# A change to a kernel

A Trainium2 kernel in raw Bass. Each change is traced through the code before it is run; then its result is given, and at the end why.

## The inputs

From the reference program:

~~~python
D_MODEL = 1024
BATCH = 1
SEQ = 1024
DEPTH = 1
CTX_LEN = 256
GRID_W = 64
D_MIX = D_MODEL
D_GMLP = D_MIX // 2
G_A = 4
GA_DIM = D_GMLP // G_A
CHUNK_A = 2 * GRID_W
D_MLSTM = D_MIX - D_GMLP
H_B = 4
HV = D_MLSTM // H_B
HK = HV // 2
D_QK = H_B * HK
CONV_W = 3
CHUNK_B = 128
N_GATES = 4 * H_B
D_IN = 2 * D_GMLP + 2 * D_QK + 2 * D_MLSTM + N_GATES
D_FF = 4 * D_MODEL
ALPHA = (2 * DEPTH) ** 0.25
BETA = (8 * DEPTH) ** -0.25
LN_EPS = 1e-5
_first_inputs = first_inputs
_narrow_inputs = first_inputs
DEPTH_2 = 2
HEAD_DIM = 64
ROT_DIM = HEAD_DIM // 4
ROPE_THETA = 500000.0
BLOCK = 128
NORM_EPS = 1e-6
RWKV_HEADS = 6
RWKV_WIDTH = RWKV_HEADS * HEAD_DIM
DECAY_RANK = 64
ICL_RANK = 64
GN_EPS = 64e-5
DECAY_SCALE = math.exp(-0.5)
DSA_HEADS = 4
DSA_WIDTH = DSA_HEADS * HEAD_DIM
IDX_HEADS = 8
IDX_DIM = 32
IDX_ROT_DIM = IDX_DIM // 4
DSA_TOPK = 256
DIL_WINDOWS = (128, 512, 2048)
DIL_RATES = (1, 4, 16)
DIL_GROUPS = 3
DIL_HEADS_PER_GROUP = 2
PLE_DIM = 256
def setup_inputs(seed=0):
    out = dict(first_inputs(seed))
    for name, value in second_inputs(seed + 1).items():
        if name != "x":
            out[name + "_2"] = value
    return out
def setup_inputs(seed=0):
    import zlib
    import numpy as np
    out = dict(_drawn_inputs(seed))
    spreads = {}
    factors = {'norm_g_2': 8.0,
     'rwkv_w_up_2': 200.0,
     'rwkv_a0_2': 8.0,
     'rwkv_a_up_2': 4.734,
     'rwkv_k_k_2': 200.0,
     'rwkv_k_a_2': 8.0,
     'rwkv_r_k_2': 5.496,
     'rwkv_ln_g_2': 200.0,
     'rwkv_ln_b_2': 200.0,
     'ple_norm_g_2': 200.0,
     'p_2': 57.995,
     'rwkv_w0_2': 39.774,
     'ple_w_gate_2': 64.0,
     'ple_w_proj_2': 58.278}
    for name, (base, spread) in spreads.items():
        noise = np.random.default_rng([zlib.crc32(name.encode()), seed]).standard_normal(out[name].shape)
        drawn = base * np.exp(spread * noise) if base else spread * noise
        out[name] = __import__('jax').numpy.asarray(drawn.astype(out[name].dtype))
    for name, factor in factors.items():
        out[name] = (out[name] * factor).astype(out[name].dtype)
    return out
~~~

## The kernel

This version passes the check below. Parts that the changes do not touch are left out, as marked.

~~~python
from collections import Counter
from contextlib import ExitStack
import math
import numpy as np
from itertools import chain, islice
import concourse.bass as bass
from concourse import mybir
F32 = mybir.dt.float32
U8 = mybir.dt.uint8
BF16 = mybir.dt.bfloat16
ALU = mybir.AluOpType
ACT = mybir.ActivationFunctionType
X = mybir.AxisListType.X
P = 128
D = 1024
KC = D // P
SEQ = 1024
CTX = 256
NT = SEQ // P
NTC = CTX // P
DMA = 16
# ... lines 22 to 33 left out
START = 0
ROOM = 10368
def carve(room, at, shape):
    n = math.prod(shape)
    v = room[:, at:at + n]
    names = "abcdef"[:len(shape)]
    if len(shape) == 1:
        return v
    return v.rearrange(f"p ({' '.join(names)}) -> p {' '.join(names)}", **dict(zip(names, shape)))
# ... lines 43 to 51 left out
    def sb(self, name, shape, dt=F32):
        return self.stack.enter_context(self.nc.sbuf_tensor(f"{self.name}_{name}", shape, dt))
    def ps(self, name, shape, dt=F32):
        return self.stack.enter_context(self.nc.psum_tensor(f"{self.name}_{name}", shape, dt))
    def sem(self, name):
        s = self.stack.enter_context(self.nc.semaphore(f"{self.name}_{name}"))
        self.sems.append(s)
        return s
# ... lines 60 to 73 left out
        self.eng, self.sem, self.base, self.k, self.n = eng, sem, trip * per_trip, 0, per_trip
# ... lines 75 to 93 left out
def bc_mid(ap, n):
    return ap.unsqueeze(1).to_broadcast([ap.shape[0], n, ap.shape[1]])
# ... lines 96 to 101 left out
def front(nc, A, hT, hC, W):
    NA, NCH, G = NT + NTC, 4, 4
    HK = KC // 2
    with Phase(nc, "front") as ph:
        ident = ph.sb("ident", [P, P])
# ... lines 107 to 114 left out
        acc = ph.ps("acc", [P, 2, COL])
# ... lines 116 to 118 left out
        (cond_in, const_in, bias_in, padded, cond_silu, step, ada_made, part_out, cols_made, mod_ready, var_ready, sd_ready, normed, turned, placed) = (
            ph.sem(n) for n in names.split())
# ... lines 121 to 129 left out
        with ph.block() as block:
# ... lines 131 to 162 left out
                def s(ins):
                    count[0] += 1
                    ins.then_inc(step, 1)
                    dve.wait_ge(step, START + count[0])
# ... lines 167 to 213 left out
            def _(act):
                def root(n):
# ... lines 216 to 268 left out
def tiles(ap, cols):
    return ap[:, cols].rearrange("(t p) n -> p t n", p=P)
# ... lines 271 to 274 left out
def mlstm_in(nc, A, S, hT, hC, WO):
    NJ, NA = 2 * H_B, NT + NTC
# ... lines 277 to 280 left out
    CHUNKS = ZIN_CHUNKS
# ... lines 282 to 292 left out
    with Phase(nc, "zin") as ph:
        wt, w_in = WO["wt"], WO["w_in"]
        ident, ones = ph.sb("ident", [P, P]), ph.sb("ones", [P, P])
# ... lines 296 to 300 left out
        ot = ph.sb("ot", [P, 4, COL])
        zero = ph.sb("zero", [8, IN2 // 8])
        gt, lf, lg = (ph.sb(n, [P, NA, 16]) for n in ("gt", "lf", "lg"))
# ... lines 304 to 307 left out
        acc = ph.ps("acc", [P, 2, COL])
# ... lines 309 to 328 left out
        with ph.block() as block:
# ... lines 330 to 495 left out
            def _(act):
# ... lines 497 to 523 left out
                def keys(j):
# ... lines 525 to 572 left out
            def _(dve):
                count = [0]
                def s(ins):
                    count[0] += 1
                    ins.then_inc(step, 1)
                    dve.wait_ge(step, START + count[0])
# ... lines 579 to 615 left out
                def masked(j):
# ... lines 617 to 692 left out
def mid_buffers(ph, F):
    M = {"ident": ph.sb("ident", [P, P]), "wsT": ph.sb("wsT", [P, G_A, P]), "bs": ph.sb("bs", [P, G_A]), "rows": ph.sb("rows", [P, 3, 512]),
# ... lines 695 to 701 left out
    at = ROW_LAT + MID_ORDER[n] * P
    sp.dma_start(M["uv"][n % 3], S["z1"][at:at + P, 0:1024].rearrange("p (a n) -> p a n", a=2)).then_inc(M["z_in"][n % 3], DMA)
def mid_load_o(sp, S, M, n):
    at = ROW_LAT + MID_ORDER[n] * P
# ... lines 706 to 712 left out
def mlstm_chain(nc, A, S, M, F, hT, wt):
# ... lines 714 to 718 left out
    with Phase(nc, "chain") as ph:
# ... lines 720 to 731 left out
        ot = ph.sb("ot", [P, 3, COL])
        inter = ph.ps("inter", [P, 3, 2, COL])
        acc = ph.ps("acc", [P, 2, COL])
# ... lines 735 to 740 left out
        with ph.block() as block:
# ... lines 742 to 807 left out
                def s(ins):
                    count[0] += 1
                    ins.then_inc(step, 1)
                    dve.wait_ge(step, START + count[0])
# ... lines 812 to 903 left out
            def _(pe):
# ... lines 905 to 914 left out
                rounds = late()
# ... lines 916 to 939 left out
def mid(nc, A, S, ph, W, M, F, hT, Z):
    row = lambda q: S["mod"][0, q * D:(q + 1) * D]
    NG = G_A
    ident, wsT, bs, rows, big, scale, shift, H, const_in = (M[n] for n in "ident wsT bs rows big scale shift H const_in".split())
# ... lines 944 to 959 left out
    gstep, mstep, dstep, scale_ready, o_ready, var0, sd0, nb0, vn_scaled, hs_scaled, vn_ready, mixed_ready, y_ready = (
        ph.sem(n) for n in names)
    names = "turned taken_a taken_v wo_made summed var1 sd1 nb1 scaled1 x1_ready var2 sd2r nbr2 xn_ready".split()
    turned, taken_a, taken_v, wo_made, summed, var1, sd1, nb1, scaled1, x1_ready, var2, sd2r, nbr2, xn_ready = (ph.sem(n) for n in names)
# ... lines 964 to 973 left out
    with ph.block() as block:
# ... lines 975 to 1006 left out
            def s(ins):
                count[0] += 1
                ins.then_inc(gstep, 1)
                gp.wait_ge(gstep, START + count[0])
# ... lines 1011 to 1030 left out
        def _(dve):
            count = [0]
            def s(ins):
                count[0] += 1
                ins.then_inc(mstep, 1)
                dve.wait_ge(mstep, START + count[0])
# ... lines 1037 to 1061 left out
            def rows_out(n):
                j = n % 2
                dve.wait_ge(hs_scaled, START + n + 1)
                dve.wait_ge(o_ready, START + n + 1)
                if n >= 2:
                    dve.wait_ge(turned, START + turn_index(1, n - 2) + 1)
                dve.tensor_tensor(y[:, j, 512:1024], H[:, MID_ORDER[n], 0, :], o[:, j, :], ALU.mult)
                dve.wait_ge(mixed_ready, START + n + 1)
                for q in range(4):
                    ins = dve.scalar_tensor_tensor(y[:, j, group(q)], mixed[:, group(q)], bs[:, q:q + 1], uv[n % 3][:, 0, group(q)], ALU.add, ALU.mult)
                ins.then_inc(y_ready, 1)
# ... lines 1073 to 1112 left out
            def token_sums():
                placed = turn_index(2, 4) + 1
# ... lines 1115 to 1157 left out
        def _(act):
            def root(var, ready, ap, n):
# ... lines 1160 to 1254 left out
def mlp(nc, A, S, F, hT, Z):
# ... lines 1256 to 1258 left out
    QT = HT * P // 2
    row = lambda q: S["mod"][0, q * D:(q + 1) * D]
    group = lambda q: slice(q * P, (q + 1) * P)
    rounds = []
# ... lines 1263 to 1271 left out
    with Phase(nc, "mlp") as ph:
# ... lines 1273 to 1284 left out
        ident = ph.sb("ident", [P, P])
        bk = ph.ps("bk", [P, 8, COL])
        const_in, b1_in, w_in, x_in, stored = ph.sem("const_in"), ph.sem("b1_in"), Z["mlp_w"], *([ph.sem(f"{n}{j}") for j in range(2)] for n in ("x_in", "stored"))
        names = "done summed tsummed part copied vready squared pair_made pair_copied pair_summed dstep astep step".split()
        done, summed, tsummed, part, copied, vready, squared, pair_made, pair_copied, pair_summed, dstep, astep, step = (ph.sem(n) for n in names)
        names = "b_ready xg_ready gated t_ready var1 sd1 nb1 centered x2_ready sq var2 sd2 rs2 xn_ready turned taken_a taken_v".split()
        b_ready, xg_ready, gated, t_ready, var1, sd1, nb1, centered, x2_ready, sq, var2, sd2, rs2, xn_ready, turned, taken_a, taken_v = (ph.sem(n) for n in names)
# ... lines 1292 to 1315 left out
        with ph.block() as block:
# ... lines 1317 to 1377 left out
            def _(dve):
                count = [0, 0]
                def s(ins):
                    count[0] += 1
                    ins.then_inc(step, 1)
                    dve.wait_ge(step, START + count[0])
# ... lines 1384 to 1387 left out
                def token_sums(half):
# ... lines 1389 to 1391 left out
                    t1 = d(dve.tensor_tensor(tsums[:, 0, :, :], b12, b11, ALU.subtract))
                    dve.wait_ge(dstep, START + t1)
                    t2 = d(dve.tensor_tensor(tsums[:, 1, :, :], b22, tsums[:, 0, :, :], ALU.subtract))
# ... lines 1395 to 1397 left out
                def weight_sums(n):
# ... lines 1399 to 1414 left out
                    t1, t2, t4 = (sums[:, j, q, :] for q in range(3))
# ... lines 1416 to 1427 left out
                def combine_up(n):
                    u = up_index(n)
                    b26, b74 = bk[:, 4 * (u % 2), :], bk[:, 4 * (u % 2) + 2, :]
                    t1, t2 = slice(0, QT), slice(QT, 2 * QT)
# ... lines 1432 to 1578 left out
            def _(act):
# ... lines 1580 to 1624 left out
                def root(n):
# ... lines 1626 to 1698 left out
            def _(pe):
# ... lines 1700 to 1703 left out
                def up(n):
# ... lines 1705 to 1710 left out
                    t1, t2, t4 = (tsums[:, q, :, :] for q in range(3))
# ... lines 1712 to 1733 left out
                def down(n):
# ... lines 1735 to 1740 left out
                    t1, t2, t4 = (sums[:, n % 2, k, :] for k in range(3))
# ... lines 1742 to 1815 left out
def first_block(nc, A, S, hT, Z):
    with Phase(nc, "first") as fp:
# ... lines 1818 to 1827 left out
        with Phase(nc, "mid") as ph:
            M = mid_buffers(ph, F)
# ... lines 1830 to 1853 left out
HD = 64
# ... lines 1855 to 1857 left out
RW = 384
RWH = RW // HD
RW_IN = 4 * RW + 128
DSA_IN = 936
DSA0 = RW_IN
DIL0 = RW_IN + DSA_IN
IN2 = DIL0 + 4 * 384
DSA_H = 4
IDX_H, IDX_D = 8, 32
TOPK = 256
CH = 64
# ... lines 1869 to 1873 left out
    V, at = {}, 0
# ... lines 1875 to 1887 left out
    V, at = {}, 0
# ... lines 1889 to 1893 left out
class Opening:
    NAMES = "wd_turned wdT_ready lowrank pre halved sig cums cums_out ex_ready fn_ready f_ready x4_ready r6_ready step".split()
    def __init__(self, ph, L, hT, V, low, high):
        self.sem = {n: ph.sem(n) for n in self.NAMES}
        self.L, self.V, self.low, self.high = L, V, low, high
        self.zc, self.kk = rwkv_buffers(hT)
# ... lines 1900 to 1941 left out
    def vector(self, dve):
        s, V = self.sem, self.V
        la, k2, bb, t1, f, fn, x4, yo = (self.spare[n] for n in ("la", "k2", "bb", "t1", "f", "fn", "x4", "yo"))
# ... lines 1945 to 1951 left out
        dve.tensor_tensor(la[:, 1, :], self.high[:, 0:RW], rows[:, 1, :], ALU.add).then_inc(s["pre"], 1)
# ... lines 1953 to 1956 left out
        dve.scalar_tensor_tensor(t1[:, :], la[:, 1, :], -1.0, rows[:, 2, :], ALU.add, ALU.mult).then_inc(s["step"], 1)
        dve.tensor_tensor(bb[:, 0, :], kk0, la[:, 1, :], ALU.mult).then_inc(s["step"], 1)
        yield
        dve.wait_ge(s["step"], START + 2)
        dve.scalar_tensor_tensor(k2[:, 0, :], t1[:, :], 1.0, k, ALU.add, ALU.mult).then_inc(s["step"], 1)
        yield
        dve.wait_ge(s["cums_out"], START + 1)
        dve.scalar_tensor_tensor(f[:, 0, :], f[:, 5, :], -0.5, f[:, 4, :], ALU.mult, ALU.add).then_inc(s["step"], 1)
# ... lines 1965 to 1970 left out
        dve.tensor_tensor(t1[:, :], r, k2[:, 0, :], ALU.mult).then_inc(s["step"], 1)
        dve.wait_ge(s["step"], START + 5)
        dve.tensor_tensor(t1[:, :], t1[:, :], rows[:, 3, :], ALU.mult).then_inc(s["step"], 1)
# ... lines 1974 to 1984 left out
def rwkv_rows(sp, S, hT, in_, m):
    zc, kk = rwkv_buffers(hT)
    sp.dma_start(zc[:, m % 4, :], S["z2"][m * P + 1:(m + 1) * P + 1, 0:RW_IN]).then_inc(in_[m % 4], DMA)
    sp.dma_start(kk[:, m % 4, :], S["kk"][m * P:(m + 1) * P, :]).then_inc(in_[m % 4], DMA)
def rwkv(nc, A, S, l, hT, Z, L, W, ph):
    NG = 3
    LV = 5
    with ph:
        O = L["opening"]
        V = rwkv_constants(A, l, L["early"])["views"]
        ident = L["ident"]
        id64, tri, blk, masks, first, levels, rows, ups = (V[n] for n in "id64 tri blk masks first levels rows ups".split())
        zc, kk = rwkv_buffers(hT)
        U = rwkv_spare(L["spare"])
        wdT, la, k2, bb, t1, f, fn, x4, yo = (U[n] for n in ("wdT", "la", "k2", "bb", "t1", "f", "fn", "x4", "yo"))
# ... lines 2000 to 2008 left out
        first_in, const_in, in_ = L["rw_first"], L["rw_const"], L["rw_in"]
# ... lines 2010 to 2019 left out
        K = NG * LV
# ... lines 2021 to 2025 left out
        both = (slice(0, 64), slice(64, 128))
        T_of = lambda n, h, pr: Tb[pr, n % 2, h // 2, 0, h % 2, :]
        TT_of = lambda n, h, pr: Tb[pr, n % 2, h // 2, 1, h % 2, :]
        with ph.block() as block:
# ... lines 2030 to 2078 left out
            def _(dve):
                count = [O.STEPS]
                def s(ins):
                    count[0] += 1
                    ins.then_inc(step, 1)
                    dve.wait_ge(step, START + count[0])
# ... lines 2085 to 2090 left out
                def keys(m):
# ... lines 2092 to 2133 left out
                def mask(n, h):
# ... lines 2135 to 2195 left out
            def _(act):
                def low(m):
# ... lines 2198 to 2295 left out
            def _(pe):
# ... lines 2297 to 2303 left out
                def low(m):
# ... lines 2305 to 2473 left out
T0 = TOPK // P
# ... lines 2475 to 2480 left out
    step, passed = ph.sem("search_step"), ph.sem("search_passed")
# ... lines 2482 to 2512 left out
TILE_ORDER = list(range(T0)) + list(range(NT - 1, T0 - 1, -1))
def dsa_attend(nc, A, S, l_, hT, Z, L_, B, sc, rph):
    NM = NT * DSA_H
    R = rwkv_constants(A, l_, L_["early"])
# ... lines 2517 to 2523 stand in the diff
        nm, l = ph.sb("nm", [P, NM]), ph.sb("l", [P, NM])
        pT = ph.sb("pT", [P, 4, 4, P])
        o = carve(room, 8 * SEQ, [2, DSA_H, HD])
        oT = ph.sb("oT", [P, 2, 2 * P])
# ... lines 2528 to 2536 stand in the diff
        for p in range(NM // 2):
            t = TILE_ORDER[2 * p // DSA_H]
            for b0 in range(0, t + 1, 4):
                units.append((p, b0, min(4, t + 1 - b0)))
        of_pair = [[u for u, x in enumerate(units) if x[0] == p] for p in range(NM // 2)]
        ends_tile = {of_pair[2 * i + 1][-1]: i for i in range(NT)}
        LATE = next(DSA_H * i for i in range(T0, NT) if (TILE_ORDER[i] + 1) * P <= COL)
        upto = lambda m: 2 * of_pair[m // 2][-1] + m % 2 + 1
        with ph.block() as block:
            @block.sync
# ... lines 2547 to 2552 stand in the diff
                for dst, src in R["const"]:
                    sp.dma_start(dst, src).then_inc(L_["rw_const"], DMA)
                sp.wait_ge(L_["last_stored"], START + 3 * DMA)
                for i, t in enumerate(TILE_ORDER):
                    sp.wait_ge(row_done, START + i + 1)
                    sp.dma_start(S["y2"][t * P:(t + 1) * P, :], o[:, i % 2, :, :].rearrange("p h c -> p (h c)")).then_inc(stored[i % 2], DMA)
            @block.tensor
            def _(pe):
# ... lines 2561 to 2569 stand in the diff
                        w = min(COL, L - c)
                        for h in range(2):
                            pr = slice(64 * h, 64 * h + 64)
                            mm = pe.matmul(acc[:, h, c // COL, 0:w], B["qT"][pr, p % 2, t * P:(t + 1) * P], B["kT"][pr, c:c + w], start=True, stop=True)
                    mm.then_inc(made, 1)
                def turn(u, h):
                    p, b0, nb = units[u]
                    m, k = 2 * p + h, 2 * u + h
                    pe.wait_ge(expd, START + m + 1)
                    if k >= 2:
                        pe.wait_ge(pT_ready, START + k - 1)
                    for b in range(nb):
                        mm = pe.transpose(tp[:, k % 2, b, :], att[:, m % 4, (b0 + b) * P:(b0 + b + 1) * P], ident[:, :])
                    mm.then_inc(turned, 1)
                def values(u):
                    p, b0, nb = units[u]
                    i = p // 2
                    pe.wait_ge(pT_ready, START + 2 * u + 2)
                    if b0 == 0 and p % 2 == 0 and i >= 2:
                        pe.wait_ge(oT_taken, START + i - 1)
                    for b in range(nb):
                        for h in range(2):
                            mm = pe.matmul(po[64 * h:64 * h + 64, i % 2, p % 2 * P:(p % 2 + 1) * P], B["v"][:, b0 + b, :], pT[:, (2 * u + h) % 4, b, :],
                                           start=b0 + b == 0, stop=b0 + b == TILE_ORDER[i])
                    if u in ends_tile:
                        mm.then_inc(o_made, 1)
                def turn_back(i):
                    pe.wait_ge(oT_taken, START + i + 1)
                    if i >= 2:
                        pe.wait_ge(o_read, START + i - 1)
                    for q in range(2):
# ... lines 2601 to 2607 stand in the diff
                        if p == LATE // 2:
                            pe.wait_ge(masked, START + LATE)
                        next(opening)
                    if p + 1 < NM // 2:
                        scores(p + 1)
                    for u in of_pair[p]:
                        turn(u, 0)
                        turn(u, 1)
                        if u >= 1:
# ... lines 2617 to 2624 stand in the diff
            def _(gp):
                count = [0]
                def s(ins):
                    count[0] += 1
                    ins.then_inc(gstep, 1)
                    gp.wait_ge(gstep, START + count[0])
                gp.memset(ones[:, :], 1.0).then_inc(ones_set, 1)
# ... lines 2632 to 2646 stand in the diff
                count = [0]
                def s(ins):
                    count[0] += 1
                    ins.then_inc(step, 1)
                    dve.wait_ge(step, START + count[0])
                def choose(i):
# ... lines 2653 to 2661 stand in the diff
                    s(dve.scalar_tensor_tensor(cand[:, 0:L], x[:, :], lo, g, ALU.is_gt, ALU.subtract))
                    yield
                    s(dve.tensor_tensor_scan(p_, ones[:, 0:L], cand[:, 0:L], 0.0, ALU.mult, ALU.add))
                    yield
                    dve.scalar_tensor_tensor(p_, p_, need[:, 0:1], cand[:, 0:L], ALU.is_le, ALU.mult).then_inc(chosen, 1)
                    dve.wait_ge(chosen, START + i - T0 + 1)
                    yield
# ... lines 2669 to 2679 stand in the diff
                    dve.wait_ge(expd, START + DSA_H * (i + 1))
                    ls = l[:, DSA_H * i:DSA_H * (i + 1)]
                    dve.reciprocal(ls, ls).then_inc(inv_ready, 1)
                    if i >= 2:
                        dve.wait_ge(stored[i % 2], START + i // 2 * DMA)
                    dve.wait_ge(inv_ready, START + i + 1)
                    dve.tensor_tensor(o[:, i % 2, :, :], po[:, i % 2, 256:512].rearrange("p (h c) -> p h c", h=DSA_H), bc_last(ls, HD), ALU.mult).then_inc(o_read, 1)
                    dve.wait_ge(o_read, START + i + 1)
# ... lines 2688 to 2710 stand in the diff
                def exps(m):
                    t = TILE_ORDER[m // DSA_H]
                    a = att[:, m % 4, 0:(t + 1) * P]
                    act.wait_ge(masked, START + m + 1)
                    act.activation(a, a, ACT.Exp, scale=-1.0, bias=nm[:, m:m + 1], accum_out=l[:, m:m + 1]).then_inc(expd, 1)
                def take(k):
                    nb = units[k // 2][2]
                    act.wait_ge(turned, START + k + 1)
                    act.activation(pT[:, k % 4, 0:nb, :], tp[:, k % 2, 0:nb, :], ACT.Copy).then_inc(pT_ready, 1)
# ... lines 2720 to 2725 stand in the diff
                for p in range(NM // 2):
                    ahead = iter([m for m in (2 * p + 2, 2 * p + 3) if m < NM])
                    for u in of_pair[p]:
                        take(2 * u)
                        take(2 * u + 1)
                        if u - 1 in ends_tile:
                            take_rows(ends_tile[u - 1])
                        for m in islice(ahead, 2 // len(of_pair[p])):
# ... lines 2734 to 2739 stand in the diff
        return [(slice(0, P), slice(0, NT), rows.rearrange("(n p) c -> p n c", p=P))]
    if RATES[gi] == 4:
        v = rows.rearrange("(b j r) c -> b j r c", r=4, j=P)
        return [(slice(0, P), slice(b, NT, 2), v[b]) for b in range(2)]
    v = rows.rearrange("(j n m) c -> m j n c", n=NT, m=2)
    return [(slice(64 * m, 64 * m + 64), slice(0, NT), v[m]) for m in range(2)]
def dil_buffers(Z):
    room = Z["room"]
    return carve(room, 0, [3 * NT, 6, HD]).rearrange("p (g n) h c -> p g n h c", g=3), carve(room, 9216, [3, 2 * P]), carve(room, 9984, [3 * NT, 2, 8])
# ... lines 2749 to 2772 left out
def dilated(nc, A, S, l, Z, L, W):
    NG = 3
    with Phase(nc, "dil") as ph:
        z, masks, cs = dil_buffers(Z)
        ident = L["ident"]
        qk = carve(L["spare"], 0, [2, 2, NT, P])
        att = carve(L["early"], 0, [4, 2, 2 * P])
# ... lines 2780 to 2786 left out
        roped = L["roped"]
        made, masked, expd, turned_p, pT_ready, o_made, o_out = (
            ph.sem(n) for n in "made masked expd turned_p pT_ready o_made o_out".split())
        const_in, in_ = L["dil_const"], L["dil_in"]
# ... lines 2791 to 2795 left out
        with ph.block() as block:
# ... lines 2797 to 2806 left out
            def _(dve):
                def take_scores(m):
                    mk = masks[:, 0, :] if has_prev(m) else masks[:, 2 if m // NT == 2 else 1, P:]
# ... lines 2810 to 2920 left out
def tail(nc, A, S, l, ph, W, hT, Z, L, out):
    last = out is not None
    ident = L["ident"]
# ... lines 2924 to 2931 left out
    room = Z["room"]
# ... lines 2933 to 2943 left out
    mstep, exped, mix_ready, scaled_y, merged, turned, taken_a, taken_v, proj_made, projected, wo_made, x1_half, x1_ready, sq1, var1, sd1, rs1, xa_ready = (
        ph.sem(n) for n in names)
# ... lines 2946 to 2948 left out
    ystep, gstep, var3, sd3, normed, blended = (ph.sem(n) for n in names)
# ... lines 2950 to 2959 left out
    with ph.block() as block:
# ... lines 2961 to 3015 left out
            def s(ins):
                count[0] += 1
                ins.then_inc(gstep, 1)
                gp.wait_ge(gstep, START + count[0])
# ... lines 3020 to 3036 left out
            def s(ins):
                count[0] += 1
                ins.then_inc(mstep, 1)
                dve.wait_ge(mstep, START + count[0])
# ... lines 3041 to 3149 left out
        def _(act):
# ... lines 3151 to 3166 left out
            def root(var, sd, q, n):
# ... lines 3168 to 3216 left out
        def _(pe):
# ... lines 3218 to 3258 left out
            for p in range(-1, NT + 3):
# ... lines 3260 to 3274 left out
                    turn(1, p + 1, merged, yr[:, (p + 1) % 2, :])
                if p + 5 < NT:
                    proj_product(p + 5)
# ... lines 3278 to 3284 stand in the diff
    sp.dma_start(wt[:, i % 2, :, 0:w], A["w_in_2"][l].rearrange("(k p) n -> p k n", p=P)[:, :, c:c + w]).then_inc(sem, DMA)
def win2(nc, A, S, l, hT, Z, L, B, sc):
    CHUNKS = WIN_CHUNKS
    NCH, LOCAL, RING = len(CHUNKS), 3, 3
    SHIFTED = ("v", "g", "low", "r", "k")
    ON_POOL = 4
    order = [i for i, c in enumerate(CHUNKS) if c[0] in SHIFTED]
    shapes = [i for i in order if CHUNKS[i][0] in ("g", "low")]
    G, LOW, R, K = (next(i for i, c in enumerate(CHUNKS) if c[0] == n) for n in ("g", "low", "r", "k"))
    slot = lambda i: i if i < 2 else (i - LOCAL) % 2
    groups = [(t, c, hq) for t in range(T0, NT) for c in range(0, (t + 1) * P, COL) for hq in range(2)]
    EARLY = 5
    with Phase(nc, "win2") as ph:
        room, early = Z["room"], L["early"]
        wt, mu = carve(room, 0, [2, KC, RW]), carve(room, 6144, [len(order), RW])
        tmp, cs = carve(room, 8064, [4, NT * 40]), carve(room, 9344, [NT, 2, 12])
        n6, k_k = carve(room, 9536, [NT, RWH]), room[:, 9584:9584 + RW]
        ikd, kd = carve(early, 0, [NT, 4, IDX_D]), carve(early, 1024, [NT, 2, HD])
        ot, kk, ident, causal = B["ot"], B["kk"], L["ident"], B["causal"]
        zp = ph.sb("zp", [P, NT, RW])
        rl = ph.sb("rl", [P, 4, 2, COL])
# ... lines 3306 to 3315 stand in the diff
        def shift(eng, i, step, q0, done):
            w = CHUNKS[i][2]
            q = order.index(i)
            z, d = ot[:, slot(i), :, 0:w], zp[:, :, 0:w]
            eng.wait_ge(zp_in, START + (q + 1) * 4 * DMA)
            eng.tensor_tensor(d, d, z, ALU.subtract).then_inc(step, 1)
            eng.wait_ge(step, START + 2 * (q - q0) + 1)
            eng.tensor_tensor(d, d, bc_mid(mu[:, q, 0:w], NT), ALU.mult).then_inc(step, 1)
            eng.wait_ge(step, START + 2 * (q - q0) + 2)
            eng.tensor_tensor(z, z, d, ALU.add).then_inc(done, 1)
        with ph.block() as block:
            @block.sync
            def _(sp):
# ... lines 3329 to 3345 left out
                for i, (kind, c, w) in enumerate(CHUNKS):
# ... lines 3347 to 3351 left out
                    sp.wait_ge(evicted, START + (i + 1) * NT)
                    if i in order:
# ... lines 3354 to 3356 left out
                        sp.dma_start(zp[1:113, :, 0:w], ot[0:112, j, :, 0:w]).then_inc(zp_in, DMA)
                        sp.dma_start(zp[113:P, :, 0:w], ot[112:P - 1, j, :, 0:w]).then_inc(zp_in, DMA)
                        sp.dma_start(zp[0:1, 1:NT, 0:w], ot[P - 1:P, j, 0:NT - 1, 0:w]).then_inc(zp_in, DMA)
                        sp.dma_start(zp[0:1, 0, 0:w], S["z2"][0:1, c:c + w]).then_inc(zp_in, DMA)
                        shifted(q)
                        if i in shapes:
# ... lines 3363 to 3375 stand in the diff
            def _(pe):
                def half(i, t, q0):
                    w, u = CHUNKS[i][2], i * NT + t
                    if q0 == 0:
                        if t == 0:
                            pe.wait_ge(w_in[i % 2], START + (i // 2 + 1) * DMA)
                        if u >= RING:
                            pe.wait_ge(evicted, START + u + 1 - RING)
                    for k in range(q0, q0 + KC // 2):
                        mm = pe.matmul(acc[:, u % RING, 0:w], hT[:, k, t * P:(t + 1) * P], wt[:, i % 2, k, 0:w], start=k == 0, stop=k == KC - 1)
                    if q0 > 0:
                        mm.then_inc(made, 1)
                def turn(n, a, b, dup):
# ... lines 3389 to 3392 left out
                    if n >= 1:
                        pe.wait_ge(placed, START + n)
                    pe.transpose(tp[:, 0, :], ot[:, j, t, a:a + P], ident[:, :])
                    pe.transpose(tp[:, 1, :], ot[:, j, t, b:b + P], ident[:, :])
                    pe.transpose(tp[:, 2, :], dup[:, t, :, :], ident[:, :]).then_inc(turned, 1)
                def score(g):
                    t, c, hq = groups[g]
                    w = min(COL, (t + 1) * P - c)
                    pe.wait_ge(placed, START + t + 1)
                    if g >= 1:
                        pe.wait_ge(relu, START + 2 * g)
                    for r in range(4):
                        pr = slice(32 * r, 32 * r + 32)
                        mm = pe.matmul(pair[:, r, 0:w], B["iqT"][pr, hq, t * P:(t + 1) * P], B["ikT"][pr, c:c + w], start=True, stop=True,
                                       tile_position=(32 * r, 0))
# ... lines 3408 to 3414 stand in the diff
                            g += 1
                        half(i, t, KC // 2)
                        if i == 1:
# ... lines 3418 to 3424 left out
            def _(act):
# ... lines 3426 to 3442 left out
                def place(n, qT, kT):
# ... lines 3444 to 3446 left out
                    act.activation(kT[:, at], tp[:, 2, :], ACT.Copy).then_inc(placed, 1)
                def rectify(g):
                    t, c, hq = groups[g]
                    w = min(COL, (t + 1) * P - c)
                    act.wait_ge(scored, START + g + 1)
                    for p in range(2):
                        e = 2 * g + p
                        if e >= 4:
                            act.wait_ge(summed, START + 2 * (e - 3))
                        act.activation(rl[:, e % 4, :, 0:w], pair[:, 2 * p:2 * p + 2, 0:w], ACT.Relu, scale=float(IDX_D) ** -0.5).then_inc(relu, 1)
                def shape(i):
                    kind, c, w = CHUNKS[i]
                    z = ot[:, slot(i), :, 0:w] if kind == "g" else ot[:, slot(i), :, 0:64]
                    act.wait_ge(g_shifted, START + order.index(i) + 1)
# ... lines 3461 to 3467 stand in the diff
                        evict(i, t)
                        if i == 1:
                            place(t, B["iqT"], B["ikT"])
                        if i == 3:
                            place(NT + t, B["qT"], B["kT"])
                        if g < len(groups) and (i == 1 and t >= NT - EARLY or i in (2, 3)):
                            rectify(g)
                            g += 1
                        if i == G + 1 and t == 5:
# ... lines 3477 to 3485 stand in the diff
                for i in order[:ON_POOL]:
                    shift(gp, i, gstep, 0, g_shifted)
            @block.vector
            def _(dve):
                count = [0, 0]
                def s(ins):
                    count[0] += 1
                    ins.then_inc(rstep, 1)
                    dve.wait_ge(rstep, START + count[0])
                def turn_rope(i, nh, w, half, f0, k0, dup):
# ... lines 3496 to 3498 left out
                    dve.wait_ge(evicted, START + (i + 1) * NT)
# ... lines 3500 to 3517 left out
                def limits(t):
# ... lines 3519 to 3521 left out
                    dve.tensor_reduce(B["hi"][:, q:q + 1], x[:, :], X, ALU.max).then_inc(ranged, 1)
                    dve.wait_ge(ranged, START + 3 * q + 2)
                    dve.tensor_tensor(x[:, t * P:(t + 1) * P], x[:, t * P:(t + 1) * P], causal[:, :], ALU.add).then_inc(ranged, 1)
                dve.wait_ge(const_in, START + 3 * DMA)
                turn_rope(0, 9, IDX_D, 4, 8, 256, ikd)
                for g, (t, c, hq) in enumerate(groups):
                    if g == EARLY:
                        turn_rope(1, 5, HD, 8, 0, 256, kd)
# ... lines 3530 to 3533 left out
                search(dve)
                by_head = lambda t: t.rearrange("p n (h c) -> p n h c", h=RWH)
# ... lines 3536 to 3553 stand in the diff
        L = {"early": early, "spare": spare, "roped": [lp.sem(f"roped{gi}") for gi in range(3)],
             "y1_stored": [lp.sem(f"y1_stored{b}") for b in range(4)], "y2_stored": [lp.sem(f"y2_stored{b}") for b in range(2)], "ident": lp.sb("ident", [P, P]), "rw_in": [lp.sem(f"rw_in{b}") for b in range(4)],
             "y3_stored": [lp.sem(f"y3_stored{gi}") for gi in range(3)],
             "dil_in": [[lp.sem(f"dil_in{gi}"), lp.sem(f"dil_v{gi}")] for gi in range(3)]}
        for n in ("last_stored", "kk_stored", "rw_first", "rw_const", "dil_const"):
            L[n] = lp.sem(n)
        with ExitStack() as st:
            sb = lambda n, sh: st.enter_context(nc.sbuf_tensor(f"{n}_{l}", sh, F32))
            B = {"qT": sb("d_qT", [P, 2, SEQ]), "kT": sb("d_kT", [P, SEQ]), "iqT": sb("d_iqT", [P, 2, SEQ]), "ikT": sb("d_ikT", [P, SEQ]),
# ... lines 3563 to 3578 left out
def constants_2():
# ... lines 3580 to 3584 left out
    halves = lambda a: np.concatenate([a[:CH, :CH], a[CH:, CH:]])
# ... lines 3586 to 3602 left out
    orders = []
# ... lines 3604 to 3616 left out
def build_program(nc, A, out):
    Phase.used.clear()
    S = scratch(nc)
    S.update(scratch_2(nc))
    with Phase(nc, "across") as ph:
        hT = ph.sb("hT", [P, KC, SEQ])
        Z = {"room": ph.sb("room", [P, ROOM]), "mlp_w": [ph.sem(f"mlp_w{j}") for j in range(2)], "win_w": [ph.sem(f"win_w{l}") for l in range(LAYERS)]}
# ... lines 3624 to 3642 left out
~~~

## The check

Each version is built for the chip and then run in the instruction-level simulator with its race detector on. The run must end, and the outputs must be finite and agree with the reference within bounds. A version can fail by a data race, a semaphore race, a deadlock, NaN or inf, wrong values, a read of memory that it has not written, or a refusal by the build. The simulator fills memory that was never written with NaN and refuses most reads of bytes that still belong to an earlier tile. The race detector takes semaphore waits and drains, with what follows from them, as order. Queue order serves between TensorE's matmuls and transposes, except in the row-tile case below; on another engine it does not order a compute instruction's write after an earlier compute instruction's read, whatever the distance. It also counts as data races, when nothing orders them, two engines on one PSUM bank and 32-partition quadrant, reads included; two matmuls from different row tiles of one tiling mode into one bank and quadrant; and two Pool instructions in which different Q7 cores both read or both write the same 16 partitions, the cores being counted from each operand's start partition. A wait on an engine's compute instruction covers its earlier compute instructions. Most reads of SBUF or PSUM bytes last written under another tensor's name are refused, padding included.

## Change 1, to the kernel above

~~~diff
--- before.py
+++ after.py
@@ -2517,7 +2517,10 @@
     with Phase(nc, "datt") as ph:
         room = Z["room"]
         ident, causal = L_["ident"], B["causal"]
-        gt, pre, mask = (carve(room, q * 2 * SEQ, [2, SEQ]) for q in range(3))
+        gt = carve(room, 0, [2, SEQ])
+        pre, mask = [room[:, 2 * SEQ:3 * SEQ], B["ikT"]], B["iqT"]
+        wt, kept_out = carve(room, 3 * SEQ, [KC, RW]), B["ot"][:, 0, :, :]
+        n6, kk = carve(room, 9536, [NT, RWH]), B["kk"]
         cand, ones = room[:, 6 * SEQ:7 * SEQ], room[:, 7 * SEQ:8 * SEQ]
         need = ph.sb("need", [P, 1])
         att = ph.sb("att", [P, 4, SEQ])
@@ -2528,9 +2531,9 @@
         acc = ph.ps("acc", [P, 2, 2, COL])
         tp = ph.ps("tp", [P, 2, 4, P])
         po = ph.ps("po", [P, 2, 512])
-        ones_set, step, gstep, made, masked, expd, turned, pT_ready, o_made, oT_taken, rows_made, inv_ready, o_read, row_done, chosen, mask_ready = (
+        ones_set, step, gstep, made, masked, expd, turned, pT_ready, o_made, oT_taken, rows_made, inv_ready, o_read, row_done, chosen, mask_ready, kept_made, kept_taken, kk_ready = (
             ph.sem(n) for n in ("ones_set step gstep made masked expd turned pT_ready o_made oT_taken rows_made inv_ready o_read row_done chosen "
-                                "mask_ready").split())
+                                "mask_ready kept_made kept_taken kk_ready").split())
         stored = L_["y2_stored"]
         O = L_["opening"] = Opening(rph, L_, hT, R["views"], acc[:, 0, 1, :], acc[:, 1, 1, :])
         units = []
@@ -2547,6 +2550,12 @@
             def _(sp):
                 for dst, src in R["first"]:
                     sp.dma_start(dst, src).then_inc(L_["rw_first"], DMA)
+                sp.wait_ge(kk_ready, START + NT // 2)
+                sp.dma_start(tiles(S["kk"], slice(0, RW)), kk[:, :, :]).then_inc(L_["kk_stored"], DMA)
+                sp.wait_ge(kept_taken, START + len(KEPT))
+                _, c, w = WIN_CHUNKS[-1]
+                z2 = S["z2"][1 + KEPT[0] * P:SEQ + 1, :]
+                sp.dma_start(tiles(z2, slice(c, c + w)), kept_out[:, KEPT[0]:NT, :]).then_inc(L_["last_stored"], DMA)
                 sp.wait_ge(L_["kk_stored"], START + DMA)
                 for m in range(4):
                     rwkv_rows(sp, S, hT, L_["rw_in"], m)
@@ -2561,9 +2570,21 @@
                 def keep_busy(j, n):
                     for _ in range(n):
                         pe.matmul(po[:, j, 256:512], B["v"][:, 0:2, :].rearrange("p b c -> p (b c)"), B["g"][:, 0, :], start=True, stop=True)
+                def kept():
+                    for k, t in enumerate(KEPT):
+                        if k >= 2:
+                            pe.wait_ge(kept_taken, START + k - 1)
+                        for q in range(KC):
+                            mm = pe.matmul(acc[:, k % 2, 1, 0:RW], hT[:, q, t * P:(t + 1) * P], wt[:, q, :], start=q == 0, stop=q == KC - 1)
+                            if q == KC - 1:
+                                mm.then_inc(kept_made, 1)
+                            if q % 4 == 3:
+                                yield
                 def scores(p):
                     t = TILE_ORDER[p // 2]
                     L = (t + 1) * P
+                    if p == 2 * T0:
+                        pe.wait_ge(kept_taken, START + len(KEPT))
                     if p >= 1:
                         pe.wait_ge(masked, START + 2 * p)
                     for c in range(0, L, COL):
@@ -2601,7 +2622,10 @@
                         mm = pe.transpose(po[:, i % 2, 256 + q * P:256 + (q + 1) * P], oT[:, i % 2, q * P:(q + 1) * P], ident[:, :])
                     mm.then_inc(rows_made, 1)
                 scores(0)
-                keep_busy(0, 16)
+                KEPT_AT = [1, 1, 2, 0]
+                rounds = kept()
+                next(rounds)
+                next(rounds)
                 opening = O.tensor(pe)
                 for p in range(NM // 2):
                     if LATE // 2 <= p < LATE // 2 + 3:
@@ -2617,8 +2641,10 @@
                             values(u - 1)
                         if u - 2 in ends_tile:
                             turn_back(ends_tile[u - 2])
-                    if p < DSA_H:
-                        keep_busy(p // 2, 8 if p == DSA_H - 1 else 2)
+                    for _ in range(KEPT_AT[p] if p < DSA_H else 0):
+                        next(rounds)
+                    if p == DSA_H - 1:
+                        keep_busy(1, 4)
                 values(len(units) - 1)
                 turn_back(NT - 1)
             @block.gpsimd
@@ -2632,15 +2658,16 @@
                 for i, t in enumerate(TILE_ORDER):
                     L, j = (t + 1) * P, i % 2
                     mk = mask[:, j, :]
-                    if i >= 2:
+                    if i == 0:
+                        continue
+                    if i > 2:
                         gp.wait_ge(masked, START + DSA_H * (i - 1))
                     if t < T0:
-                        if t > 0:
-                            s(gp.memset(mk[:, 0:t * P], 0.0))
+                        s(gp.memset(mk[:, 0:t * P], 0.0))
                         gp.tensor_copy(mk[:, t * P:L], causal[:, :]).then_inc(mask_ready, 1)
                         continue
                     gp.wait_ge(chosen, START + i - T0 + 1)
-                    s(gp.tensor_tensor(mk[:, 0:L], pre[:, j, 0:L], gt[:, j, 0:L], ALU.add))
+                    s(gp.tensor_tensor(mk[:, 0:L], pre[j][:, 0:L], gt[:, j, 0:L], ALU.add))
                     gp.tensor_scalar(mk[:, 0:L], mk[:, 0:L], -1.0, BIG, ALU.add, ALU.mult).then_inc(mask_ready, 1)
             @block.vector
             def _(dve):
@@ -2653,9 +2680,9 @@
                     t, j = TILE_ORDER[i], i % 2
                     L, q = (t + 1) * P, t - T0
                     x, lo, hi = sc[q], B["lo"][:, q:q + 1], B["hi"][:, q:q + 1]
-                    g, p_ = gt[:, j, 0:L], pre[:, j, 0:L]
+                    g, p_ = gt[:, j, 0:L], pre[j][:, 0:L]
                     if i >= T0 + 2:
-                        dve.wait_ge(mask_ready, START + i - 1)
+                        dve.wait_ge(mask_ready, START + i - 2)
                     s(dve.tensor_scalar(g, x[:, :], hi, 0.0, ALU.is_gt, ALU.add, accum_out=need[:, :]))
                     s(dve.tensor_scalar(need[:, :], need[:, :], -1.0, float(TOPK), ALU.mult, ALU.add))
                     yield
@@ -2669,11 +2696,13 @@
                 def attend(m):
                     i = m // DSA_H
                     L = (TILE_ORDER[i] + 1) * P
-                    dve.wait_ge(mask_ready, START + i + 1)
+                    if i >= 1:
+                        dve.wait_ge(mask_ready, START + i)
+                    keys = mask[:, i % 2, 0:L] if i >= 1 else causal[:, :]
                     dve.wait_ge(made, START + m // 2 + 1)
                     if m >= 4:
                         dve.wait_ge(turned, START + upto(m - 4))
-                    dve.tensor_tensor_reduce(att[:, m % 4, 0:L], acc[:, m % 2, :, :].rearrange("p a n -> p (a n)")[:, 0:L], mask[:, i % 2, 0:L],
+                    dve.tensor_tensor_reduce(att[:, m % 4, 0:L], acc[:, m % 2, :, :].rearrange("p a n -> p (a n)")[:, 0:L], keys,
                                              -float(HD) ** -0.5, BIG, ALU.add, ALU.min, nm[:, m:m + 1]).then_inc(masked, 1)
                 def rows_out(i):
                     dve.wait_ge(rows_made, START + i + 1)
@@ -2688,23 +2717,27 @@
                     dve.tensor_tensor(o[:, i % 2, :, :].rearrange("p h c -> p (h c)"), o[:, i % 2, :, :].rearrange("p h c -> p (h c)"),
                                       B["g"][:, TILE_ORDER[i], :], ALU.mult).then_inc(row_done, 1)
                 DVE_AT = {2: 1, 3: 1, 4: 1, 5: 2, 6: 1, 7: 1}
+                def keys_out(c):
+                    by_head = lambda v: v[:, 2 * c:2 * c + 2, :].rearrange("p n (h c) -> p n h c", h=RWH)
+                    dve.tensor_tensor(by_head(kk), by_head(kk), n6[:, 2 * c:2 * c + 2, :].unsqueeze(3).to_broadcast([P, 2, RWH, HD]), ALU.mult).then_inc(kk_ready, 1)
                 opening = O.vector(dve)
+                steps = chain.from_iterable(choose(i) for i in range(T0, NT))
+                next(steps)
                 dve.wait_ge(ones_set, START + 1)
-                steps = chain.from_iterable(choose(i) for i in range(T0, NT))
                 for m in range(NM):
                     i, h = m // DSA_H, m % DSA_H
                     attend(m)
-                    if m == 1:
-                        for _ in range(4):
-                            next(steps)
-                    if m in (3, 5) or i >= T0:
+                    for _ in range({1: 1, 3: 2, 5: 1, 7: 1}.get(m, 0) if i < T0 else 1):
                         next(steps, None)
-                    if h == DSA_H - 1 and i >= 1:
-                        rows_out(i - 1)
+                    if i == 1:
+                        keys_out(h)
+                    if h == 1 and i >= 2:
+                        rows_out(i - 2)
                     for _ in range(DVE_AT.get(m - LATE, 0)):
                         next(opening)
                 for _ in opening:
                     pass
+                rows_out(NT - 2)
                 rows_out(NT - 1)
             @block.scalar
             def _(act):
@@ -2720,6 +2753,9 @@
                 def take_rows(i):
                     act.wait_ge(o_made, START + i + 1)
                     act.activation(oT[:, i % 2, :], po[:, i % 2, 0:2 * P], ACT.Copy).then_inc(oT_taken, 1)
+                def take_kept(k):
+                    act.wait_ge(kept_made, START + k + 1)
+                    act.activation(kept_out[:, KEPT[k], :], acc[:, k % 2, 1, 0:RW], ACT.Copy).then_inc(kept_taken, 1)
                 opening = O.scalar(act)
                 exps(0)
                 exps(1)
@@ -2734,6 +2770,8 @@
                             exps(m)
                             if LATE <= m - 2 < LATE + 5:
                                 next(opening)
+                    if p < len(KEPT):
+                        take_kept(p)
                 take_rows(NT - 1)
 def dil_views(rows, gi):
     if RATES[gi] == 1:
@@ -3278,7 +3316,8 @@
                 if one and now:
                     gate_product(p - 1, 1)
 WIN_CHUNKS = [("idx", DSA0 + 384, 296), ("qkv", DSA0, 384), ("dg", DSA0 + 680, 256), ("", DIL0, 384), ("v", 2 * RW, RW), ("", DIL0 + 384, 384),
-              ("g", 3 * RW, RW), ("", DIL0 + 768, 384), ("low", 4 * RW, P), ("r", 0, RW), ("k", RW, RW), ("gate", DIL0 + 1152, 384)]
+              ("g", 3 * RW, RW), ("gate", DIL0 + 1152, 384), ("low", 4 * RW, P), ("r", 0, RW), ("k", RW, RW), ("", DIL0 + 768, 384)]
+KEPT = list(range(NT - 3, NT))
 def win_weights(sp, A, Z, l, i, sem):
     kind, c, w = WIN_CHUNKS[i]
     wt = carve(Z["room"], 0, [2, KC, RW])
@@ -3306,10 +3345,11 @@
         acc = ph.ps("acc", [P, RING, COL])
         tp = ph.ps("tp", [P, 4, P])
         pair = ph.ps("pair", [P, 4, COL])
-        last_stored, kk_stored = L["last_stored"], L["kk_stored"]
-        (const_in, mu_in, made, evicted, roped, turned, placed, scored, relu, summed, ranged, rstep, zp_in, gstep, dstep, g_shifted, d_shifted, shaped, n6_ready,
-         root, kk_ready) = (ph.sem(n) for n in ("const_in mu_in made evicted roped turned placed scored relu summed ranged rstep zp_in gstep dstep "
-                                                           "g_shifted d_shifted shaped n6_ready root kk_ready").split())
+        warm = ph.sb("warm", [P, 1])
+        last_stored = L["last_stored"]
+        (const_in, mu_in, made, evicted, roped, turned, placed, scored, relu, summed, ranged, rstep, zp_in, gstep, dstep, g_shifted, d_shifted, shaped, keyed, squared, n6_ready,
+         root) = (ph.sem(n) for n in ("const_in mu_in made evicted roped turned placed scored relu summed ranged rstep zp_in gstep dstep "
+                                                           "g_shifted d_shifted shaped keyed squared n6_ready root").split())
         w_in, stored = [Z["win_w"][l], ph.sem("w_in1")], [ph.sem(f"stored{j}") for j in range(2)]
         search = dsa_search(ph, B, sc)
         z2 = S["z2"][1:SEQ + 1, :]
@@ -3363,13 +3403,9 @@
                             sp.wait_ge(shaped, START + shapes.index(i) + 1)
                     sp.dma_start(tiles(z2, slice(c, c + w)), ot[:, j, :, 0:w]).then_inc(stored[j], DMA)
                 kind, c, w = CHUNKS[-1]
-                for t0, t1 in ((0, 4), (4, 6)):
+                for t0, t1 in ((0, 3), (3, KEPT[0])):
                     sp.wait_ge(evicted, START + (NCH - 1) * NT + t1)
                     sp.dma_start(tiles(z2[t0 * P:t1 * P, :], slice(c, c + w)), ot[:, slot(NCH - 1), t0:t1, 0:w]).then_inc(last_stored, DMA)
-                sp.wait_ge(kk_ready, START + 1)
-                sp.dma_start(tiles(S["kk"], slice(0, RW)), kk[:, :, :]).then_inc(kk_stored, DMA)
-                sp.wait_ge(evicted, START + NCH * NT)
-                sp.dma_start(tiles(z2[6 * P:SEQ, :], slice(c, c + w)), ot[:, slot(NCH - 1), 6:NT, 0:w]).then_inc(last_stored, DMA)
                 for j in range(2):
                     sp.wait_ge(stored[j], START + (NCH - 1 - LOCAL + 1 - j) // 2 * DMA)
             @block.tensor
@@ -3408,7 +3444,7 @@
                     mm.then_inc(scored, 1)
                 g = 0
                 for i in range(NCH):
-                    for t in range(NT):
+                    for t in range(NT if i + 1 < NCH else KEPT[0]):
                         half(i, t, 0)
                         if i == 3 and g < len(groups):
                             score(g)
@@ -3461,7 +3497,7 @@
                     act.activation(z, z, ACT.Silu if kind == "g" else ACT.Tanh).then_inc(shaped, 1)
                 g = 0
                 for i in range(NCH):
-                    for t in range(NT):
+                    for t in range(NT if i + 1 < NCH else KEPT[0]):
                         if i == 3 and g < len(groups):
                             rectify(g)
                             g += 1
@@ -3477,9 +3513,14 @@
                             shape(G)
                         if i == R and t == 3:
                             shape(LOW)
-                        if i == NCH - 1 and t == NT - 3:
-                            act.wait_ge(n6_ready, START + 1)
-                            act.activation(n6[:, :, :], n6[:, :, :], ACT.Sqrt).then_inc(root, 1)
+                        if i == NCH - 1 and t == 0:
+                            act.activation(warm[:, :], ident[:, 0:1], ACT.Sqrt)
+                for c in range(2):
+                    at = slice(c * NT // 2, (c + 1) * NT // 2)
+                    act.wait_ge(keyed, START + c + 1)
+                    act.activation(zp[:, at, :], kk[:, at, :], ACT.Square).then_inc(squared, 1)
+                act.wait_ge(n6_ready, START + 2)
+                act.activation(n6[:, :, :], n6[:, :, :], ACT.Sqrt).then_inc(root, 1)
             @block.gpsimd
             def _(gp):
                 gp.wait_ge(mu_in, START + (len(order) + 1) * DMA)
@@ -3536,18 +3577,17 @@
                 dve.wait_ge(mu_in, START + (len(order) + 1) * DMA)
                 shift(dve, K, dstep, ON_POOL, d_shifted)
                 dve.wait_ge(d_shifted, START + 1)
-                dve.tensor_tensor(kk[:, :, :], ot[:, slot(K), :, 0:RW], bc_mid(k_k[:, :], NT), ALU.mult).then_inc(dstep, 1)
-                dve.wait_ge(dstep, START + 3)
-                dve.tensor_tensor(zp[:, :, :], kk[:, :, :], kk[:, :, :], ALU.mult).then_inc(dstep, 1)
-                dve.wait_ge(dstep, START + 4)
-                dve.tensor_reduce(n6[:, :, :], by_head(zp[:, :, :]), X, ALU.add).then_inc(n6_ready, 1)
+                halves = [slice(c * NT // 2, (c + 1) * NT // 2) for c in range(2)]
+                for at in halves:
+                    dve.tensor_tensor(kk[:, at, :], ot[:, slot(K), at, 0:RW], bc_mid(k_k[:, :], NT // 2), ALU.mult).then_inc(keyed, 1)
+                for c, at in enumerate(halves):
+                    dve.wait_ge(squared, START + c + 1)
+                    dve.tensor_reduce(n6[:, at, :], by_head(zp[:, at, :]), X, ALU.add).then_inc(n6_ready, 1)
                 dve.wait_ge(root, START + 1)
                 dve.tensor_scalar(n6[:, :, :], n6[:, :, :], 1e-12, None, ALU.max).then_inc(dstep, 1)
-                dve.wait_ge(dstep, START + 5)
+                dve.wait_ge(dstep, START + 3)
                 dve.reciprocal(n6[:, :, :], n6[:, :, :]).then_inc(dstep, 1)
-                dve.wait_ge(dstep, START + 6)
-                dve.tensor_tensor(by_head(kk[:, :, :]), by_head(kk[:, :, :]), n6[:, :, :].unsqueeze(3).to_broadcast([P, NT, RWH, HD]),
-                                  ALU.mult).then_inc(kk_ready, 1)
+                dve.wait_ge(dstep, START + 4)
 def layer(nc, A, S, l, hT, Z, out):
     with Phase(nc, "layer") as lp:
         early, spare = lp.sb("early", [P, 2880]), lp.sb("spare", [P, 9324])
~~~

### Trace

1. Hunks in order.
- datt buffers: `gt` at room 0..2048, `pre` = room 2048..3072 and `B["ikT"]`, `mask` = `B["iqT"]`, `wt` at room 3072..6144, `kept_out` = ot slot 0, `n6` at 9536, `kk`.
- New semaphores kept_made, kept_taken, kk_ready.
- sync: the kk store and the last z2 store move here.
- tensor: `kept()`, a wait in `scores`, `KEPT_AT`, fewer `keep_busy`.
- gpsimd: mask loop skips i == 0.
- vector: `choose` and `attend` waits; `keys_out`; `rows_out(i - 1)` at h == 3 becomes `rows_out(i - 2)` at h == 1.
- scalar: `take_kept`.
- win2: chunk order, the last chunk stops at tile 5, Square/Sqrt on ACT, kk in halves, n6 multiply removed.

2. Room layout. Chunk 11 uses weight slot 11 % 2 = 1, offset KC*RW = 3072, which is where datt's `wt` starts; it ends at 6144, where `cand` begins. `slot(11)` = (11-3) % 2 = 0, which matches `kept_out`. `gt` and `pre[0]` end at 3072. `o` holds 8192..8704 and `n6` 9536..9584. All of these stay under the room name. iqT and ikT are overwritten after their only printed readers, the win2 scores, in an earlier phase. No overlap here.

3. Does `kept()` run out or stay unfinished? KC = 8 gives yields at q = 3 and 7, two for each of three tiles, six in all. The `next` calls are 2 + 1 + 1 + 2 = 6. The increment at q == 7 precedes the last yield, so kept_made reaches 3 by the end of p = 2.

4. Banks of kept: `acc[:, k % 2, 1, 0:RW]`. Scores of tiles 0 and 1 have L = 128 and 256, so they touch only the first of each pair of banks; `attend` reads the same. k = 2 reuses bank (0,1) after kept_taken >= 1. `scores(4)`, the first with L = 1024, waits kept_taken >= 3. ACT supplies it by `take_kept(2)` at the end of p = 2, whose kept_made 3 PE issues before p = 3. No circular wait.

5. hT is read by kept, and `rwkv_rows` overwrites it. SP waits kept_taken >= 3 before the last store and loads the rows after that, so the matmuls are finished. last_stored receives two increments in win2, (0,3) and (3,5), and one in datt: 3*DMA. kk_ready reaches four through `keys_out(0..3)`, equal to NT // 2.

6. Mask counts. gp now produces for i = 1..7, so mask_ready is i after tile i, and `attend` waits i. `choose(i)` from i = 4 waits i - 2, the tile that last read the same `gt` and `pre` slot. gp at i = 3 waits masked >= 8, which covers i = 1; i = 2 takes the untouched slot 0. Steps: one before the loop, then 1, 2, 1, 1 at m = 1, 3, 5, 7. Four steps are done at m = 3, so chosen 1 exists before attend(8). Eight are done at m = 9, before attend(12). No stall.

7. win2's tail: `keyed` precedes Square into zp, `squared` precedes the reduce, n6_ready 2 precedes Sqrt, root precedes the max, and the dstep values 3 and 4 follow the two shift increments. The stores wait evicted 11*8+3 and 11*8+5, and both are reached. The loop's handling of the last chunk is left out.

8. The moved `rows_out`. It reads `po[:, i % 2, 256:512]` on VectorE, over all 128 partitions. One `po[:, j]` is 512 fp32, exactly one 2 KiB bank. `values` of tile i writes `po[64 * h:64 * h + 64, i % 2, ...]` in the same bank as tile i - 2. What keeps `rows_out(0)` away from the values of i = 2?

9. Old order: `rows_out(0)` came after attend(7) and before attend(8). values of p = 4 need pT_ready from m = 8, which needs expd, then masked 9, which attend(8) gives. A wait on attend(8) covers earlier DVE work, so the read of po was ordered before the write.

10. New order on DVE: attend(8), a step, attend(9), a step, then `rows_out(0)`, then attend(10). Units: u0, u1 are tile 0, u2, u3 are tile 1, and p = 4 (tile 7) is u4 (b0 = 0) and u5 (b0 = 4). PE in p = 4 issues scores(5), turn(4,0), turn(4,1), values(3), turn(5,0), turn(5,1), values(4). `values(4)` is the first write to po bank 0 for i = 2.

11. The waits ahead of values(4):
- scores(5): `masked >= 10`, which is attend(9).
- turn(4,*) and turn(5,*): expd >= 10 at most, from masked 10, and pT_ready up to 10.
- values(4): `pT_ready >= 10`, and `oT_taken >= 1`, which is ACT's copy of the left half.
pT_ready 10 is ACT's take(9), issued before exps(10) on ACT, so it carries nothing of attend(10). Every route to DVE stops at attend(9), just before `rows_out(0)`.

12. Does another line close it? On PE `o_read` is waited on only in `turn_back(i)` for i >= 2; turn_back(2) comes after the whole of tile 7's values. The LATE waits concern m = 24 on. In the other direction `rows_out(0)` waits rows_made >= 1, expd >= 4 and its own semaphores. All are met before values(4), and attend(9) waits turned only for older units. Neither side is ordered after the other.

13. So PE's write to columns 0:128 and DVE's read of columns 256:512 share po bank 0 in every quadrant with no order. Disjoint columns do not help: the Trainium skill's PSUM page says a PE write and a VectorE read collide by bank and quadrant, not by address. The pattern repeats for i = 3..7, where `rows_out(i - 2)` follows attend(4i + 1), while the first values of tile i need only that attend.

14. Weighing: the kept products, the relocated masks and the counts close. The po bank pair is unordered from tile i = 2 on, and no printed wait covers it. The forecast is a reported PSUM bank conflict between `values(4)` and the multiply in `rows_out(0)`.

Verdict before the run: it fails with a data race (chance of passing: 8 in 100).

### Result

The version failed with a data race.

~~~text
PsumBankConflict: PSUM bank conflict (core 0): PE WRITE(datt_po) and the earlier DVE READ(datt_po) both use PSUM bank 6, partitions 0-31, and nothing orders them: the earlier instruction is DVE instruction #2160 and engine PE is only synchronized with DVE instructions through #2157.
Prior Instruction I-11416 : DVE TensorTensor wait:S[datt_inv_ready]>=1 out=[dt.float32@across_room_set+8192:[[10368, 128], [1, 256]]] in=[dt.float32@datt_po_set+256:[[1024, 128], [1, 256]], dt.float32@datt_l_set:[[32, 128], [1, 4], [0, 64]]] op=AluOpType.mult  update:S[datt_o_read]++1
Current Instruction I-10895 :  PE Matmult wait:S[datt_oT_taken]>=1 out=[dt.float32@datt_po_set:[[1024, 64], [1, 128]]] in=[dt.float32@datt_pT_set:[[2048, 128], [1, 128]], dt.float32@d_v_0_set:[[512, 128], [1, 64]]] start_tensor_calc=True stop_tensor_calc=False tile_size=(128, 64) tile_position=(0, 0) 
~~~

## Trying a fix

Steps 8 to 13 found it: PE's `datt_po` write waiting on `datt_oT_taken` >= 1 is `values(4)`, while DVE #2160, incrementing `datt_o_read`, is `rows_out(0)`'s multiply. PE reaches only #2157. The bank's next values need `o_read` >= i - 1.

~~~diff
--- before.py
+++ after.py
@@ -2609,4 +2609,5 @@
                     if b0 == 0 and p % 2 == 0 and i >= 2:
                         pe.wait_ge(oT_taken, START + i - 1)
+                        pe.wait_ge(o_read, START + i - 1)
                     for b in range(nb):
                         for h in range(2):
~~~

The first values of tile i now follow the read in `rows_out(i - 2)`, for i = 2 to 7. The risk is a deadlock: that read needs attend(4i + 1), whose scores PE issues in pair 2i - 1, and `turn_back(i - 2)`, issued at least two units before these values. The late opening steps ahead of it use rounds PE has already issued, likely without a cycle. A second fault, hidden so far in the left-out lines, weighs most. Chance of passing: 88 in 100.

The patched version passed the check.

The run confirms that the added wait closes the conflict and brings no deadlock; the patched version was not run on a chip. It cures the fault and gives up any overlap of the next `values` with the multiply. The `oT_taken` wait is redundant beside it. Running `rows_out(i - 2)` at `h == 0`, before attend(4i + 1), is another place, untested. The forecast's "likely without a cycle" rested partly on left-out opening lines.

## Why change 1 failed

The Trainium skill's PSUM page gives the rule: a TensorE write and a VectorE read are guarded by bank and quadrant, so disjoint columns of one `po[:, j]` still need an order. Before the change `rows_out(0)` preceded attend(8), so the masked wait covered its read.

On a chip, overlap in time would raise PSUM_COLLISION and mostly give the reader wrong data; whether the two would overlap is not run.

The trace in hindsight. The forecast was right, for the real cause. Steps 8 to 12 decided it: the read placed after attend(9), and PE's waits stopping at that attend.

Step 13 is false in part, and with it step 14's "from tile i = 2 on": the repeat holds for i = 3..5 but not for i = 6 and 7. Those are tiles 3 and 2, which have one unit per pair, so their first `values` is issued after the `turn` calls of the tile's second pair; `expd >= 4i + 4` there reaches attend(4i + 3), past `rows_out(i - 2)`. Step 3's six `next` calls, step 5's three increments and step 11's waits recount correctly. Step 7 left the handling of the last chunk open because its lines are left out; the patched version keeps those lines and passes, so that doubt does not fail the check. The added wait covers every i >= 2, so it also closes the repeat for i = 3..5.

To carry over. When a read of a PSUM bank is moved later on its engine, find which wait of the next writer on another engine to that bank and quadrant covered it before, and count whether that wait still reaches past the read, even where the columns are disjoint.
